# Token mixing block: attention, bidirectional delta-rule recurrence, pooling and output projection

A Trainium2 kernel in Tile, and a series of changes to it. Each change is traced through the code, then its result is given.

The kernel processes the tokens of two sequences in blocks of 512 and tiles of 128. Phase 1 projects each block with matmuls on fp16 high and low parts, convolves it, takes the norms of queries and keys, transposes keys and values, and computes the gates; intermediate results go to DRAM tiles such as `KX`, `KV` and `VT`. Phase 2 prepares gates, pooling and rotary queries and keys, `deltanet` runs the triangular factors and the two-directional recurrence, and phase 3 does attention and the output projection. TensorE writes PSUM tiles whose tags are bank names chosen in rotation by `bank`, while ScalarE and VectorE evacuate them and GpSimd works on tiles in SBUF. Tile derives all semaphores from the traced accesses, and each tag's number of buffers limits how far the stages overlap.

## The inputs

The reference program's inputs, by name, type and shape:

~~~text
x_prompt: float32 [1, 2048, 1024]
x_sample: float32 [1, 512, 1024]
norm_w: float32 [1, 1024]
w_in: float32 [1, 1024, 3088]
sgu_w: float32 [1, 4, 128, 128]
sgu_b: float32 [1, 4, 128]
conv_w: float32 [1, 5, 768]
a_log: float32 [1, 2, 4]
dt_bias: float32 [1, 2, 4]
dn_norm_w: float32 [1, 64]
q_norm_w: float32 [1, 64]
k_norm_w: float32 [1, 64]
pool_w: float32 [1, 4, 64, 64]
pool_scale: float32 [1, 256]
w_out: float32 [1, 1024, 1024]
~~~

## The kernel

This version passes the check below. Parts that the changes do not touch are left out, as marked.

~~~python
from contextlib import ExitStack
import concourse.bass as bass
import concourse.tile as tile
from concourse import mybir
from concourse._compat import with_exitstack
F32 = mybir.dt.float32
F16 = mybir.dt.float16
I32 = mybir.dt.int32
AF = mybir.ActivationFunctionType
ALU = mybir.AluOpType
AX = mybir.AxisListType
PSUM = bass.MemoryType.PSUM
DRAM = bass.MemoryType.DRAM
WS = 256.0
IWS = 1.0 / WS
MS = 1.0 / 16.0
EPS = 1e-6
KSC = 16.0
SSC = 8.0
DSC = 16.0
KNOW = False
EARLY = 4
RP = 500000
NAA = 3
MAGIC = float(0x5F3759DF)
class Trunk:
    BANKS = dict(A=("a0", "a1"), B=("b0", "b1"), C=("c",), D=("d0", "d1"), E=("e",),
                 S=("a0", "a1", "b1"), O=("b0",), M=("c", "d1", "d0"), X=("e",), P=("a0", "a1", "e"),
                 AA=("a0", "a1", "d0"), NA=("a0", "a1"), B0=("b0", "b1", "c", "e"), S0=("a0", "a1"), M0=("c", "b1"), X0=("e",),
                 M2=("c", "d1"), X1=("e", "d0"), X2=("e", "d0", "a0", "a1", "b1", "c"), S2=("a0", "a1", "b1"))
    def __init__(self, tc, NP, NS, ins, outs):
        self.tc, self.nc = tc, tc.nc
        self.I, self.O = ins, outs
# ... lines 34 to 40 left out
    def rsqrt_pool(self, pool, y, x, shape, tag):
        G, V = self.nc.gpsimd, self.nc.vector
        t = pool.tile(shape, F32, tag=tag + "_t", name=tag + "_t", bufs=2)
# ... lines 44 to 49 left out
    def rsqrt(self, pool, y, x, shape, tag):
        V = self.nc.vector
        t = pool.tile(shape, F32, tag=tag + "_t", name=tag + "_t", bufs=2)
        V.tensor_scalar(y.bitcast(I32), x.bitcast(I32), -0.5, MAGIC, op0=ALU.mult, op1=ALU.add)
        for _ in range(3):
            V.tensor_tensor(t, y, y, op=ALU.mult)
            V.scalar_tensor_tensor(t, t, -0.5, x, op0=ALU.mult, op1=ALU.mult)
            V.scalar_tensor_tensor(y, t, 1.5, y, op0=ALU.add, op1=ALU.mult)
    def pool(self, ctx, name, bufs=1, side="left"):
        p = ctx.enter_context(self.tc.tile_pool(name=name, bufs=bufs, side=side, reuse_waits="tile"))
        self.pools.append((name, p))
        return p
    def split3(self, parts, x, V=None):
        V = V or self.nc.vector
# ... lines 64 to 67 left out
    def bank(self, tag, shape, name):
        g = self.BANKS[tag]
        self.turn[tag] = self.turn.get(tag, -1) + 1
        return self.ps.tile(shape, F32, tag=g[self.turn[tag] % len(g)], name=name, bufs=1)
    def split_w(self, pool, src, cols, tag, stage=None):
        nc = self.nc
        t = pool.tile([128, 2, 8, cols], F16, tag=tag, name=tag)
# ... lines 75 to 80 left out
    def stage(self):
        return self.st.tile([128, 8, 128], F32, tag="wst", name="wst")
    def split_w_sb(self, t, w):
        nc = self.nc
        nc.scalar.activation(t[:, 0], w, AF.Copy, scale=WS)
        nc.vector.scalar_tensor_tensor(t[:, 1], w, WS, t[:, 0], op0=ALU.mult, op1=ALU.subtract)
# ... lines 87 to 101 left out
    def consts(self, ctx):
        tc, nc, I = self.tc, self.nc, self.I
        self.cp = cp = self.pool(ctx, "const")
        self.nw = cp.tile([128, 8], F32, name="nw")
        self.ident = cp.tile([128, 128], F32, name="ident")
        self.ps = ctx.enter_context(tc.tile_pool(name="psum", bufs=1, space=PSUM))
        self.dram = ctx.enter_context(tc.tile_pool(name="dram", bufs=1, space=DRAM))
        NB, NT = self.NB, self.NT
        d = self.dram
        self.XS = [d.tile([128, 2, 8, 512], F16, name=f"xs{b}") for b in range(NB)]
        self.KX = [d.tile([4, 3, 64, 4, 2, 128], F16, name=f"kx{b}") for b in range(NB)]
        self.KV = [d.tile([4, 128, 512], F32, name=f"kv{b}") for b in range(NB)]
        self.MIX = [[d.tile([128, 2, 512], F16, name=f"mix{b}_{f}") for f in range(8)] for b in range(NB)]
        self.DG = [d.tile([128, 1024], F32, name=f"dg{b}") for b in range(NB)]
        self.XL = [d.tile([128, 1024], F32, name=f"xl{b}") for b in range(NB)]
        self.OD = [d.tile([128, 4, 256], F32, name=f"od{b}") for b in range(NB)]
        self.AT = [[d.tile([128, 2, 512], F16, name=f"at{t}_{i}") for i in range(2)] for t in range(NT)]
        self.SZ = [[d.tile([128, 512], F32, name=f"sz{b}_{f}") for f in range(4)] for b in range(NB)]
        self.QS = [d.tile([2, 4, 64, 512], F16, name=f"qs{b}") for b in range(NB)]
        self.KS = [d.tile([2, 2, 64, 512], F16, name=f"ks{b}") for b in range(NB)]
        self.TT = [[d.tile([128, 2, 512], F16, name=f"tt{t}_{i}") for i in range(2)] for t in range(NT)]
        self.DIF = [[d.tile([128, 512], F32, name=f"dif{b}_{f}") for f in range(2)] for b in range(NB)]
        self.MXD = [[d.tile([128, 512], F32, name=f"mxd{b}_{f}") for f in range(2)] for b in range(NB)]
        self.VT = [d.tile([128, 4, 260], F16, name=f"vt{b}") for b in range(NB)]
        self.LCJ = cp.tile([128, NT, 8], F32, name="lcj")
        self.C16 = cp.tile([128, NT, 3, 8], F16, name="c16")
        self.EG = [cp.tile([128, NT, 4], F32, name=f"eg{i}") for i in range(2)]
        self.NEG = [cp.tile([128, NT, 4], F32, name=f"neg{i}") for i in range(2)]
        self.KDS = [cp.tile([128, NT, 4], F32, name=f"kds{i}") for i in range(2)]
        self.EGT = cp.tile([128, NT, 8], F32, name="egt")
        self.RQK = cp.tile([128, NT, 8], F32, name="rqk")
    def load(self, name, shape, src=None, pool=None):
        t = (pool or self.cp).tile(shape, F32, tag=name, name=name)
        self.nc.sync.dma_start(t, self.I[name] if src is None else src)
        return t
    def late_consts(self, p):
# ... lines 138 to 144 left out
        for i, n in enumerate(("negf", "negb")):
            t = cp.tile([128, 128], F16, tag=n + "h", name=n)
            nc.gpsimd.dma_start(t, I[n])
            self.neg.append(t)
        self.id16 = cp.tile([128, 128], F16, name="id16")
        nc.vector.tensor_copy(self.id16, self.ident)
        self.dnw = cp.tile([128, 1], F32, name="dnw")
# ... lines 152 to 154 left out
        self.sel = cp.tile([24, 8], F16, name="sel")
        nc.gpsimd.dma_start(self.sel, I["sel"])
    def phase1(self):
        tc, nc, I = self.tc, self.nc, self.I
        V, A, G, PE = nc.vector, nc.scalar, nc.gpsimd, nc.tensor
        NB = self.NB
        with ExitStack() as ctx:
            P = lambda n, b: self.pool(ctx, n, b, "right")
            xp, ho, sp, rp = P("x1", 5), P("h1o", 1), P("s1", 2), P("raw", 2)
            wp, he, ep, gp = P("w1", 1), P("h1e", 1), P("e1", 2), P("gt", 1)
            W, C = {}, {}
            def get_w(c, stage=None):
                if c not in W:
                    if c == "tm":
                        W[c] = self.split_w(wp, I["wtm"], 400, "wtm")
                    else:
                        W[c] = self.split_w(wp, I["wg1"][:, c * 128:(c + 1) * 128], 128, f"w1_{c}", stage)
                return W[c]
            def sgu_consts():
                C["w"] = sgu = gp.tile([128, 4, 128], F32, name="sgu")
                nc.sync.dma_start(sgu, I["sguT"])
                C["b"] = sgb = gp.tile([128, 2, 128], F32, name="sgb")
# ... lines 177 to 180 left out
            def row_sums(b):
                ss = sums[b] = sp.tile([128, 4], F32, tag="ssx", name="ssx")
                for tt in range(4):
                    t0 = b * 512 + tt * 128
                    xm = sp.tile([128, 1024], F32, tag="xm", name="xm")
                    nc.sync.dma_start(xm, I["x"][t0:t0 + 128, :])
                    A.activation(xm, xm, AF.Square, accum_out=ss[:, tt:tt + 1])
            def load_x(b):
                xt = []
                def load_xt(k):
                    if b == 0 and k > 4:
                        xk = ep.tile([128, 512], F32, tag="cv", name="xt") if k < 7 else \
                            ep.tile([128, 512], F32, tag="sq", name="xt", bufs=1)
                    else:
                        xk = xp.tile([128, 512], F32, tag="xt", name="xt")
                    nc.sync.dma_start(xk, I["xT"][k * 128:(k + 1) * 128, b * 512:(b + 1) * 512])
                    xt.append(xk)
                if b == 0:
                    r0 = rp.tile([128, 6, 516], F32, tag="raw", name="sq0")
                    x0 = rp.tile([128, 6, 516], F32, tag="raw", name="sq1")
# ... lines 201 to 217 left out
                    ss = sp.tile([128, 4], F32, tag="ss0", name="ss0")
# ... lines 219 to 226 left out
                r = sp.tile([128, 4], F32, tag="rx", name="rx")
# ... lines 228 to 232 left out
                xs = (ho if b % 2 else he).tile([128, 2, 8, 512], F16, tag="xs", name="xs")
                for k in range(8):
# ... lines 235 to 237 left out
                    if k == 3:
                        C["stt"], C["act"] = stt.ins, act.ins
                    (V if b == 0 and k % 2 else G).tensor_tensor(xs[:, 1, k, :], xt[k], xs[:, 0, k, :], op=ALU.subtract)
                nc.sync.dma_start(self.XS[b], xs)
                return xs
            def conv(b):
                raw = raws[b]
                sq_ps = self.bank("C", [128, 4, 4], "ssps")
                vs, keys = [], []
                for ct in range(6):
                    cv = ep.tile([128, 512], F32, tag="cv", name="cv")
# ... lines 249 to 252 left out
                    if ct < 4:
                        s, pair = 1 - ct // 2, ct % 2
                        dst = cv if s else ep.tile([128, 512], F32, tag=f"k{pair}", name="k", bufs=1)
# ... lines 256 to 258 left out
                        hl = ep.tile([128, 2, 512], F16, tag="hl", name="hl")
                        A.activation(hl[:, 0], dst, AF.Copy, scale=KSC)
                        V.scalar_tensor_tensor(hl[:, 1], dst, KSC, hl[:, 0], op0=ALU.mult, op1=ALU.subtract)
                        for par in range(2):
                            rows = slice(par * 64, par * 64 + 64)
                            for p in range(3):
                                nc.sync.dma_start(self.KX[b][:, p, :, par * 2 + pair, s, :].rearrange("t d f -> d t f"),
                                                  hl[rows, p % 2].rearrange("d (t f) -> d t f", t=4))
                        if not s:
                            continue
                        sq = ep.tile([128, 512], F32, tag="sq", name="sq", bufs=1)
                        A.activation(sq, dst, AF.Square)
                        for tt in range(4):
                            PE.matmul(sq_ps[:, tt, pair:pair + 3:2], sq[:, tt * 128:(tt + 1) * 128],
                                      self.ones2, start=True, stop=True)
                    else:
                        v = ep.tile([128, 512], F32, tag=f"v{ct}", name="v", bufs=1)
                        C["silu"] = A.activation(v, cv, AF.Silu).ins
                        vs.append(v)
                x8 = ep.tile([128, 4, 8], F32, tag="x8", name="x8")
                V.tensor_scalar(x8[:, :, 4:8], sq_ps, EPS, None, op0=ALU.add)
                kv = ep.tile([128, 4, 2, 4, 64], F32, tag="kv", name="kv", bufs=1)
                heads = lambda x: x.rearrange("p (a b) d -> p a b d", a=2)
                turned = lambda x: x.rearrange("p b a d -> p a b d")
                def turn(t2, parts):
                    tp = self.bank("B", [128, 2, 2, 2, 64], "tp")
                    for i in range(2):
                        for pr in range(2):
                            tt = 2 * t2 + i
                            PE.transpose(tp[:, i, pr].rearrange("p a d -> p (a d)"),
                                         parts[pr][:, tt * 128:(tt + 1) * 128], self.ident)
                    return tp
                for t2 in range(2):
                    tp = turn(t2, keys)
                    sq = ep.tile([128, 2, 4, 64], F32, tag="sq", name="sqk", bufs=1)
                    for i in range(2):
                        A.activation(heads(kv[:, 2 * t2 + i, 0]), turned(tp[:, i]), AF.Copy)
                    A.activation(sq.rearrange("p t h d -> p (t h d)"), tp.rearrange("p t b a d -> p (t b a d)"), AF.Square)
                    for i in range(2):
                        V.tensor_reduce(x8[:, 2 * t2 + i, 0:4].rearrange("p (a b) -> p b a", a=2),
                                        sq[:, i].rearrange("p (b a) d -> p b a d", b=2), axis=AX.X, op=ALU.add)
                V.tensor_scalar(x8[:, :, 0:4], x8[:, :, 0:4], EPS, None, op0=ALU.add)
                r8 = self.RQK[:, b * 4:b * 4 + 4, :]
                self.rsqrt(ep, r8, x8, [128, 4, 8], "r8")
                vsc = ep.tile([128, 4, 4], F32, tag="vsc", name="vsc")
                V.tensor_tensor(vsc, x8[:, :, 0:4], r8[:, :, 0:4], op=ALU.mult)
                V.tensor_scalar(r8[:, :, 4:8], r8[:, :, 4:8], 0.125, None, op0=ALU.mult)
                for tt in range(4):
                    if tt % 2 == 0:
                        tp = turn(tt // 2, vs)
                    V.tensor_tensor(heads(kv[:, tt, 1]), turned(tp[:, tt % 2]),
                                    vsc[:, tt, :].rearrange("p (a b) -> p a b", a=2).unsqueeze(3).to_broadcast([128, 2, 2, 64]),
                                    op=ALU.mult)
                nc.sync.dma_start(self.KV[b].rearrange("t p c -> p t c"), kv.rearrange("p t s h d -> p t (s h d)"))
            def qkv(b, xs):
                raw = rp.tile([128, 6, 516], F32, tag="raw", name="raw")
                raws[b] = raw
                for ct in range(6):
                    acc = self.bank("P", [128, 512], "acc")
                    self.mm_fm(acc, get_w(ct), xs)
                    A.activation(raw[:, ct, 2:514], acc, AF.Copy, scale=IWS)
                if b in self.first:
                    G.memset(raw[:, :, 0:2], 0.0)
                else:
                    G.tensor_copy(raw[:, :, 0:2], raws[b - 1][:, :, 512:514])
                    G.tensor_copy(raws[b - 1][:, :, 514:516], raw[:, :, 2:4])
                    conv(b - 1)
                if b in self.last:
                    G.memset(raw[:, :, 514:516], 0.0)
                    conv(b)
            def tmajor(b, xs):
                w = get_w("tm")
                av = ep.tile([128, 4, 256], F32, tag="av", name="av", bufs=1)
                vt = ep.tile([128, 4, 2, 130], F16, tag="vt", name="vt", bufs=1)
                G.memset(vt[:, :, :, 64:65], 1.0)
                G.memset(vt[:, :, :, 129:130], 0.0)
                for tt in range(4):
                    t = b * 4 + tt
                    acc = self.bank("P", [128, 512], "acct")
                    n = 0
                    for k in range(8):
                        for a, c in ((0, 0), (0, 1), (1, 0)):
                            PE.matmul(acc[:, 0:400], xs[:, a, k, tt * 128:(tt + 1) * 128], w[:, c, k, :],
                                      start=n == 0, stop=n == 23)
                            n += 1
                    A.activation(av[:, tt, :], acc[:, 0:256], AF.Copy, scale=IWS)
                    cv3 = acc[:, 256:384].rearrange("p (k d) -> p k d", k=2)
                    A.activation(vt[:, tt, :, 0:64], cv3, AF.Copy, scale=IWS)
                    V.scalar_tensor_tensor(vt[:, tt, :, 65:129], cv3, IWS, vt[:, tt, :, 0:64],
                                           op0=ALU.mult, op1=ALU.subtract)
                    A.activation(self.BA[:, t, :], acc[:, 384:400], AF.Copy, scale=IWS)
                nc.sync.dma_start(self.VT[b], vt.rearrange("p t k d -> p t (k d)"))
                sq = sp.tile([128, 16, 64], F32, tag="xm", name="sqa")
                A.activation(sq.rearrange("p a d -> p (a d)"), av.rearrange("p a d -> p (a d)"), AF.Square)
                s4 = sp.tile([128, 16], F32, tag="s4", name="s4")
                V.tensor_reduce(s4, sq, axis=AX.X, op=ALU.add)
                V.tensor_scalar(s4, s4, 1.0 / 64.0, EPS, op0=ALU.mult, op1=ALU.add)
                r4 = ep.tile([128, 16], F32, tag="r4", name="r4")
                self.rsqrt(ep, r4, s4, [128, 16], "r4")
                av3 = av.rearrange("p t (h d) -> p (t h) d", d=64)
                G.tensor_tensor(av3, av3, r4.unsqueeze(2).to_broadcast([128, 16, 64]), op=ALU.mult)
                return av
            def sgu_mix(b, av):
                for ft in range(2):
                    mx = self.bank("D", [128, 4, 128], "mx")
                    for tt in range(4):
                        for hh in range(2):
                            h = 2 * ft + hh
                            PE.matmul(mx[hh * 64:(hh + 1) * 64, tt, :], av[:, tt, h * 64:(h + 1) * 64],
                                      C["w"][:, h, :], start=True, stop=True)
                    t1 = ep.tile([128, 4, 128], F32, tag="sq", name="t1", bufs=1)
                    V.tensor_tensor(t1, mx, C["b"][:, ft:ft + 1, :].to_broadcast([128, 4, 128]), op=ALU.add)
                    nc.sync.dma_start(self.MXD[b][ft], t1.rearrange("p t i -> p (t i)"))
            self.BA = gp.tile([128, self.NT, 16], F32, name="ba")
            self.ones = gp.tile([128, 128], F32, name="ones")
# ... lines 374 to 376 left out
            early = ho.tile([128, 2, 8, 512], F16, tag="xs", name="early").bitcast(F32).rearrange(
# ... lines 378 to 396 left out
            with tc.issue_after(C["silu"]):
                self.gates(gp)
    def gates(self, p):
        tc, nc, I = self.tc, self.nc, self.I
        V, A, G, PE = nc.vector, nc.scalar, nc.gpsimd, nc.tensor
        n, ts = self.NT, slice(0, self.NT)
        sh = [128, n, 8]
        be, al = self.BA[:, ts, 0:8], self.BA[:, ts, 8:16]
        T = lambda name, shape: p.tile(shape, F32, tag=name, name=name)
        dt = T("dt", [128, 8])
        nc.sync.dma_start(dt, I["dt_bias"].rearrange("(o c) -> o c", o=1).to_broadcast([128, 8]))
        na = T("na", [128, 8])
        nc.sync.dma_start(na, I["a_log"].rearrange("(o c) -> o c", o=1).to_broadcast([128, 8]))
        A.activation(na, na, AF.Exp)
        b = T("b", sh)
        V.tensor_scalar(b, be, -80.0, -1.0, op0=ALU.max, op1=ALU.mult)
        A.activation(b, b, AF.Exp)
        V.tensor_scalar(b, b, 1.0, None, op0=ALU.add)
        V.reciprocal(b, b)
        xa, e, u, l = (T(name, sh) for name in ("xa", "e", "u", "l"))
        bc = lambda t: t.unsqueeze(1).to_broadcast(sh)
        V.tensor_tensor(xa, al, bc(dt), op=ALU.add)
        V.scalar_tensor_tensor(e, xa, -1.0, xa, op0=ALU.mult, op1=ALU.min)
        A.activation(e, e, AF.Exp)
        V.tensor_scalar(u, e, 1.0, None, op0=ALU.add)
        A.activation(l, u, AF.Ln)
        V.scalar_tensor_tensor(u, u, -1.0, e, op0=ALU.add, op1=ALU.subtract)
        V.tensor_tensor(l, l, u, op=ALU.subtract)
        V.scalar_tensor_tensor(l, xa, 0.0, l, op0=ALU.max, op1=ALU.add)
        g = l
        V.scalar_tensor_tensor(g, l, -1.0, bc(na), op0=ALU.mult, op1=ALU.mult)
        rk = self.RQK[:, ts, 0:4]
        rk2 = T("rk2", [128, n, 4])
        V.tensor_tensor(rk2, rk, rk, op=ALU.mult)
        lams = b
        V.tensor_tensor(lams.rearrange("p t (i h) -> p t i h", i=2), b.rearrange("p t (i h) -> p t i h", i=2),
                        rk2.unsqueeze(2).to_broadcast([128, n, 2, 4]), op=ALU.mult)
        lcj = self.LCJ[:, ts]
        V.tensor_scalar(lcj, lams, 1e-37, None, op0=ALU.max)
        ln = A.activation(lcj, lcj, AF.Ln).ins
        with tc.issue_after(ln):
            for i in range(2):
                lam = lams[:, :, i * 4:i * 4 + 4]
                for m, dst in ((self.mg[i], self.EG[i]), (self.lg[i], self.KDS[i])):
                    q = self.bank("D", [128, n, 4], "gq")
                    PE.matmul(q, m, g[:, :, i * 4:i * 4 + 4], start=True, stop=True)
                    A.activation(dst[:, ts], q, AF.Exp)
                q = self.bank("D", [128, n, 4], "gc")
                PE.matmul(q, self.mc[i], g[:, :, i * 4:i * 4 + 4], start=True, stop=True)
                V.tensor_tensor(lcj[:, :, i * 4:i * 4 + 4], lcj[:, :, i * 4:i * 4 + 4], q, op=ALU.subtract)
                c = T("c", [128, n, 4])
                V.tensor_copy(c, q)
                self.split3([self.C16[:, ts, k, i * 4:i * 4 + 4] for k in range(3)], c)
                V.tensor_scalar(self.EG[i][:, ts], self.EG[i][:, ts], 1.0 / (KSC * SSC), None, op0=ALU.mult)
                V.tensor_scalar(self.NEG[i][:, ts], self.EG[i][:, ts], -1.0, None, op0=ALU.mult)
                V.scalar_tensor_tensor(self.KDS[i][:, ts], self.KDS[i][:, ts], DSC, lam, op0=ALU.mult, op1=ALU.mult)
            q = self.bank("D", [128, n, 8], "gtot")
            PE.matmul(q.rearrange("p t c -> p (t c)"), self.ones, g.rearrange("p t c -> p (t c)"), start=True, stop=True)
            A.activation(self.EGT[:, ts], q, AF.Exp)
    SRC = ("bz0", "bz1", "QA", "QB", "C", "D", "cz0", "cz1", "dz0", "dz1", "au0", "au1", "az0", "az1")
    def fold(self):
        nc, I, G, PE, A = self.nc, self.I, self.nc.gpsimd, self.nc.tensor, self.nc.scalar
        self.late = []
        self.W2, self.folded, self.nw2 = {}, {}, 0
        bd = self.wp.tile([128, 2, 128], F32, name="bd")
        G.memset(bd, 0.0)
        for g in range(4):
            r = slice((g % 2) * 64, (g % 2) * 64 + 64)
            nc.sync.dma_start(bd[r, g // 2, r], I["pool_w"][g])
        self.bd = bd
    def weights(self, *names):
        nc, I, PE, A = self.nc, self.I, self.nc.tensor, self.nc.scalar
        off, src = 0, {}
        for n in self.SRC:
            wd = 64 if n in "CD" else 128
            src[n] = (off, wd)
            off += wd
        fold = {"C": (0, slice(0, 64), slice(64, 128)), "D": (0, slice(64, 128), slice(64, 128)),
                "E": (1, slice(0, 128), slice(0, 128))}
        for n in names:
            self.W2[n] = self.wp.tile([128, 2, 8, 128], F16, tag=f"w2_{self.nw2 % 5}", name="w2")
            self.nw2 += 1
            w = self.stage()
            if n in fold:
                ct, cs, cd = fold[n]
                dxt = self.stage().rearrange("p a b -> p (a b)")
                nc.sync.dma_start(dxt, I["wdxT"][ct * 128:ct * 128 + 128, :])
                m = cs.stop - cs.start
                for kh in range(2):
                    fp = self.bank("D", [128, 4, 128], "foldp")
                    for k in range(4):
                        PE.matmul(fp[:, k, 0:m], dxt[:, (kh * 4 + k) * 128:(kh * 4 + k) * 128 + 128], self.bd[:, ct, cs],
                                  start=True, stop=True)
                    A.activation(w[:, kh * 4:kh * 4 + 4, cd], fp[:, :, 0:m], AF.Copy)
            if n in src:
                o, wd = src[n]
                nc.sync.dma_start(w[:, :, 0:wd], I["wg2"][:, o:o + wd].rearrange("(k p) c -> p k c", p=128))
            self.split_w_sb(self.W2[n], w)
    def phase2(self, names, ep, shared, after=None):
        tc, nc, I = self.tc, self.nc, self.I
        V, A, G, PE = nc.vector, nc.scalar, nc.gpsimd, nc.tensor
        NB, W = self.NB, self.W2
        second = "QA" not in names
        tags = "A" if shared else "X"
        if not second:
            wp = self.wp
            qw = wp.tile([128, 4], F32, name="qw")
# ... lines 504 to 506 left out
            pedge = wp.tile([128, 2, 2, 8], F32, name="pedge")
            nc.sync.dma_start(pedge, I["pedge"])
            pinv = wp.tile([128, 2], F32, name="pinv")
            nc.sync.dma_start(pinv, I["pinv"])
            rexp, blk = [], wp.tile([128, 8], F32, name="blk")
            nc.sync.dma_start(blk, I["blk"])
            for h in (4, 2):
                rexp.append(wp.tile([3 * h, 128], F16, name=f"rexp{h}"))
                nc.gpsimd.dma_start(rexp[-1], I[f"rexp{h}"])
            self.psc = wp.tile([128, 2], F32, name="psc")
            nc.sync.dma_start(self.psc, I["pool_scale"].rearrange("(f p) -> p f", p=128))
        def tmp(name, bufs=4):
            return ep.tile([128, 528], F32, tag="tmp", name=name, bufs=bufs)
        def tmp512(name):
            return tmp(name, 4)[:, 0:512]
        pools = {}
        def gate(n, xs, dst, tags):
            acc = self.bank(tags, [128, 512], "accz")
            self.mm_fm(acc, W[n], xs)
            A.activation(dst, acc, AF.Tanh, scale=0.5 * IWS)
            V.scalar_tensor_tensor(dst, dst, 1.0, acc, op0=ALU.add, op1=ALU.mult)
        def norm_sums(sq, h):
# ... lines 529 to 532 left out
            s = ep.tile([128, 4, h], F32, tag=f"s{h}", name="s")
            V.tensor_scalar(s.rearrange("p t h -> p (t h)"), sb[:, 0:4 * h], 1.0 / 64.0, EPS, op0=ALU.mult, op1=ALU.add)
            r = ep.tile([128, 4, h], F32, tag=f"r{h}", name="r")
            self.rsqrt_pool(ep, r, s, [128, 4, h], f"r{h}")
            r16 = ep.tile([128, 4, 3, h], F16, tag=f"r16{h}", name="r16")
            self.split3([r16[:, :, i, :] for i in range(3)], r, G)
            return r16
        def norm_turn(r16, h):
            sb = self.bank("NA", [128, 512], "turned")
            for tt in range(4):
                PE.matmul(sb[0:3 * h, tt * 128:tt * 128 + 128], r16[:, tt].rearrange("p i h -> p (i h)"), self.id16,
                          start=True, stop=True)
            rt = ep.tile([12, 512], F16, tag="rt16", name="rt16", bufs=1)
            A.activation(rt[0:3 * h], sb[0:3 * h, :], AF.Copy)
            return rt
        def norm_spread(rt, h):
            rb = self.bank("NA", [128, 512], "rb")
            PE.matmul(rb, rexp[0 if h == 4 else 1], rt[0:3 * h], start=True, stop=True)
            return rb
# ... lines 552 to 557 left out
                def add(o, i, r, a, c, w):
                    n = 512 + 2 * w
                    j = 8 - w
                    G.tensor_tensor(o[r, j:j + n], i[r, j - a:j - a + n], i[r, j + c:j + c + n], op=ALU.add)
# ... lines 562 to 589 left out
        def rope_q(b, a, c, cs):
# ... lines 591 to 597 left out
            s = ep.tile([128, 2, 2, 512], F16, tag="qk16", name="q16", bufs=1)
# ... lines 599 to 602 left out
        def finish_k(b, kt, ks, rt, cs):
            with tc.high_priority(offset=4000000):
                rb = norm_spread(rt, 2)
                V.scalar_tensor_tensor(kt, kt, qw[:, 2:3], rb, op0=ALU.mult, op1=ALU.mult)
                V.scalar_tensor_tensor(ks, ks, qw[:, 3:4], rb, op0=ALU.mult, op1=ALU.mult)
            G.tensor_tensor(kt, kt, cs[:, 0], op=ALU.mult)
            G.tensor_tensor(ks, ks, cs[:, 1], op=ALU.mult)
            G.tensor_tensor(kt, kt, ks, op=ALU.add)
            s = ep.tile([128, 2, 2, 512], F16, tag="qk16", name="k16", bufs=1)[:, :, 0:1]
            A.activation(s[:, 0, 0], kt, AF.Copy)
            G.tensor_tensor(s[:, 1, 0], kt, s[:, 0, 0], op=ALU.subtract)
            store_qk(self.KS[b], s)
        late = self.late
        for b in range(NB):
# ... lines 617 to 619 left out
            for k in range(8):
                x = self.xp.tile([128, 2, 512], F16, tag="xs2", name="xs2", bufs=8)
# ... lines 622 to 650 left out
            def col(n):
                acc = self.bank("AA" if b < NAA else "A", [128, 512], "accq")
                self.mm_fm(acc, W[n], xs)
                return acc
            raw = [ep.tile([128, 528], F32, tag=f"raw{f}", name="rawp") for f in range(2)]
            q = [ep.tile([128, 512], F32, tag=f"q{i}", name="q", bufs=1) for i in range(2)]
            kt, ks = [ep.tile([128, 512], F32, tag=f"k{i}", name="k", bufs=1) for i in range(2)]
# ... lines 658 to 672 left out
            mid = {}
            def turn():
                with urgent():
                    mid["r"] = norm_turn(rq, 4)
# ... lines 677 to 692 left out
            cs = ep.tile([128, 2, 512], F32, tag="cs", name="cs", bufs=1)
            nc.sync.dma_start(cs, I["rope"][:, :, t0:t0 + 512])
            rope_q(b, q[0], q[1], cs)
            def k_sums(st={}, a=(b, kt, ks), sqk=sqk, cs=cs):
                with urgent():
                    st["r"] = norm_sums(sqk, 2)
                def turn():
                    with urgent():
                        st["r"] = norm_turn(st["r"], 2)
                late.extend([turn, lambda: finish_k(*a, st["r"], cs)])
            if KNOW:
                k_sums(st={})
            else:
                late.append(k_sums)
# ... lines 707 to 719 left out
    def phase3(self, kp, ap, post):
        tc, nc, I = self.tc, self.nc, self.I
        V, A, G, PE, NB = nc.vector, nc.scalar, nc.gpsimd, nc.tensor, self.NB
        with ExitStack() as ctx:
            wp, ep = self.pool(ctx, "wo"), self.pool(ctx, "e3", 2, "right")
            wo = []
            for k in range(8):
                t = wp.tile([128, 2, 1024], F16, name=f"wo{k}")
# ... lines 728 to 732 left out
            def w0(b):
                return "0" if b == 0 else "2" if b == self.NB - 1 else ""
            def load_q(b, h):
                qa = ap.tile([128, 512], F16, tag="qa", name="qa")
                qb = ap.tile([65, 512], F16, tag="qb", name="qb")
# ... lines 738 to 741 left out
            def row_max(seq, b, h):
# ... lines 743 to 746 left out
                mm = ap.tile([128, 4, nsc], F32, tag="mm", name="mm")
# ... lines 748 to 754 left out
                m16 = ap.tile([128, 4], F16, tag="m16", name="m16")
# ... lines 756 to 762 left out
            def attn(seq, b, h, nxt):
                s0, n, KA, KB, vt = seq
                nst, kv = n // 128, h // 2
                if h == 0:
                    ocs[b] = ap.tile([128, 4, 4, 64], F32, tag="oc", name="oc")
                oc = ocs[b]
                qa, qb = qs.pop((b, h))
                O = self.bank("O", [128, 4, 65], "O")
                for st in range(nst):
# ... lines 772 to 775 left out
                    e = ap.tile([128, 512], F32, tag="e", name="e", bufs=4)
                    A.activation(e, sp, AF.Exp)
                    next(nxt, None)
                    p = ap.tile([128, 2, 512], F16, tag="p", name="p", bufs=6)
# ... lines 780 to 787 left out
                rd = ap.tile([128, 4, 1], F32, tag="rd", name="rd")
# ... lines 789 to 794 left out
                for f in range(2):
                    sz = ap.tile([128, 512], F32, tag="sz3", name="sz3")
# ... lines 797 to 803 left out
            def outproj(b):
                mix = []
                for f in range(8):
                    m = ep.tile([128, 2, 512], F16, tag="mx3", name="mx3", bufs=16)
                    nc.sync.dma_start(m, self.MIX[b][f])
                    mix.append(m)
                for tt in range(4):
                    t0 = b * 512 + tt * 128
                    xr = ep.tile([128, 1024], F32, tag="xr", name="xr")
                    nc.sync.dma_start(xr, I["x"][t0:t0 + 128, :])
                    y = ep.tile([128, 1024], F32, tag="y", name="y")
# ... lines 815 to 826 left out
            def load_kv(s0, n):
                KA, KB = [], []
                vt = kp.tile([128, n // 512, 4, 2, 130], F16, tag=f"vt{s0}", name="vt3")
                for b in range(n // 512):
                    nc.sync.dma_start(vt[:, b].rearrange("p t k d -> p t (k d)"), self.VT[s0 // 512 + b])
                for kv in range(2):
                    ka = kp.tile([128, n], F16, tag=f"ka{s0}{kv}", name="ka")
                    kb = kp.tile([65, n], F16, tag=f"kb{s0}{kv}", name="kb")
# ... lines 835 to 888 left out
    def front(self, dp, dq):
        nc = self.nc
        V, A, G, PE = nc.vector, nc.scalar, nc.gpsimd, nc.tensor
        TTs = [dp.tile([128, 8, 128], F32, name=f"tt{d}") for d in range(2)]
        Tns = [dp.tile([128, 8, 64], F32, name=f"tn{d}") for d in range(2)]
# ... lines 894 to 896 left out
        def pre(t):
            grp = "B" if done else "B0"
            kx, ky = [dq.tile([128, 4, 2, 128], F16, tag=f"kx{i}", name="kx", bufs=2) for i in range(2)]
# ... lines 900 to 902 left out
            if t % 4 == 0:
# ... lines 904 to 907 left out
                st["ct"] = dq.tile([24, 512], F16, tag="ct", name="ct", bufs=1)
# ... lines 909 to 911 left out
            for d in range(2):
                gp = self.bank(grp, [128, 4, 128], "gp")
                PE.matmul(gp, self.id16, self.neg[d].unsqueeze(1).to_broadcast([128, 4, 128]), start=True, stop=False,
                          skip_group_check=True)
                dt = dq.tile([128, 4, 128], F32, tag="dt", name="dt", bufs=3)
                for u in range(4):
                    PE.matmul(gp[:, u, :], self.sel[:, d * 4 + u:d * 4 + u + 1].to_broadcast([24, 128]), ct,
                              start=False, stop=True, skip_group_check=True)
                for u in range(4):
                    A.activation(dt[:, u, :], gp[:, u, :], AF.Exp, bias=self.LCJ[:, t, d * 4 + u:d * 4 + u + 1])
                dts.append(dt)
            for d in range(2):
                nls.append(dp.tile([128, 4, 128], F32, tag="nl", name="nl", bufs=8 + 2 * EARLY))
# ... lines 925 to 936 left out
            for d in range(2):
                nl = nls[d]
                dg = dq.tile([128, 4, 32], F32, tag="dg", name="dg", bufs=2)
                for B in range(4):
                    r = slice(B * 32, B * 32 + 32)
                    if d == 0:
                        V.transpose(dg[r], nl[r, :, r])
                    else:
                        A.activation(dg[r], nl[r, :, r], AF.Copy)
                l0 = (t % 4 * 2 + d) * 16
                nc.sync.dma_start(self.DG[t // 4][l0:l0 + 16].rearrange("(u b) (r c) -> (b r) u c", u=4, r=32), dg)
                at = dq.tile([128, 2, 512], F16, tag="at16", name="at16", bufs=2)
                A.activation(at[:, 0], dts[d].rearrange("p u f -> p (u f)"), AF.Copy)
                G.tensor_tensor(at[:, 1], dts[d].rearrange("p u f -> p (u f)"), at[:, 0], op=ALU.subtract)
                nc.sync.dma_start(self.AT[t][d], at)
                st[t, d] = nl
        def lanes(tds):
            L = len(tds) * 16
            b = tds[0][0] // 4
            done.append(b)
            nf = dp.tile([128, 1056], F32, tag="lnl", name="lnl", bufs=1)
            xf = dp.tile([128, 1056], F32, tag="lx", name="lx", bufs=1)
# ... lines 959 to 965 left out
            def dot(out, x, y, shape):
                tmp = dp.tile([128, 1024], F32, tag="ltmp", name="ltmp", bufs=1)
# ... lines 968 to 980 left out
        def levels(t, d):
# ... lines 982 to 984 left out
            d32 = dp.tile([128, 8, 32], F32, tag=f"d32{d}", name="d32", bufs=1)
# ... lines 986 to 989 left out
            if d == 0:
                tnd = dp.tile([128, 8, 32], F32, tag="tnd", name="tnd", bufs=1)
# ... lines 992 to 1000 left out
            P = d
            for j in range(2):
                B = 2 * P + j
# ... lines 1004 to 1006 left out
            z1 = dp.tile([128, 8, 64], F32, tag=f"z{d}", name="z1", bufs=1)[:, :, 0:32]
# ... lines 1008 to 1032 left out
            z2 = dp.tile([128, 8, 64], F32, tag=f"z{d}", name="z2", bufs=1)
# ... lines 1034 to 1042 left out
            t16 = dp.tile([128, 2, 8, 128], F16, tag="tt16", name="tt16", bufs=1)
# ... lines 1044 to 1048 left out
    def recurrence(self, dp):
        nc = self.nc
        V, A, G, PE = nc.vector, nc.scalar, nc.gpsimd, nc.tensor
        S = {}
        done = {}
        def rec(t, d, seq):
            b, tt = t // 4, t % 4
            kx = dp.tile([128, 4, 2, 128], F16, tag="kx3", name="kx3", bufs=2)
            nc.sync.dma_start(kx.rearrange("p h s f -> p (h s f)"),
                              self.KX[b][tt, 0:2].rearrange("p d h s f -> (p d) (h s f)"))
            kv = dp.tile([128, 2, 4, 64], F32, tag="kv2", name="kv2", bufs=2)
            nc.sync.dma_start(kv.rearrange("p s h d -> p (s h d)"), self.KV[b][tt])
            at, TT = [dp.tile([128, 2, 4, 128], F16, tag=n, name=n, bufs=2) for n in ("at2", "tt2")]
            nc.sync.dma_start(at.rearrange("p i u f -> p i (u f)"), self.AT[t][d])
            nc.sync.dma_start(TT.rearrange("p i u f -> p i (u f)"), self.TT[t][d])
            kds = self.KDS[d][:, t, :].unsqueeze(2)
            k16 = dp.tile([128, 2, 4, 2, 64], F16, tag="kd16", name="kd16", bufs=2)
            G.tensor_tensor(k16[:, 0], kv[:, 0].unsqueeze(2).to_broadcast([128, 4, 2, 64]),
                            kds.unsqueeze(3).to_broadcast([128, 4, 2, 64]), op=ALU.mult)
            G.tensor_tensor(kv[:, 0], kv[:, 0], kds.to_broadcast([128, 4, 64]), op=ALU.mult)
            G.tensor_tensor(k16[:, 1], kv[:, 0].unsqueeze(2).to_broadcast([128, 4, 2, 64]), k16[:, 0], op=ALU.subtract)
            s = S.get((seq, d))
            up = self.bank("D", [128, 512], "up")
            ks = up.rearrange("p (q h d) -> p q h d", q=2, h=4)
            o = dp.tile([128, 4, 64], F32, tag="o", name="o", bufs=3)
            PAIRS = ((0, 0), (0, 1), (1, 0))
            each = lambda x: x.unsqueeze(2).to_broadcast([128, 4, 64])
            s2 = dp.tile([128, 4, 64], F32, tag=f"S{d}", name="S", bufs=2)
            if s is not None:
                s16 = dp.tile([128, 2, 4, 64], F16, tag=f"s16{d}", name="s16", bufs=1)
                A.activation(s16[:, 0], s, AF.Copy, scale=SSC)
                V.scalar_tensor_tensor(s16[:, 1], s, SSC, s16[:, 0], op0=ALU.mult, op1=ALU.subtract)
                for q in range(2):
                    for h in range(4):
                        for i in range(2):
                            PE.matmul(ks[:, q, h, :], kx[:, h, q, :], s16[:, i, h, :], start=i == 0, stop=i == 1)
                V.tensor_tensor(o, ks[:, 0], each(self.NEG[d][:, t, :]), op=ALU.mult)
                V.tensor_tensor(kv[:, 1], o, kv[:, 1], op=ALU.add)
                V.tensor_tensor(o, ks[:, 1], each(self.EG[d][:, t, :]), op=ALU.mult)
                G.tensor_tensor(s2, s, each(self.EGT[:, t, d * 4:d * 4 + 4]), op=ALU.mult)
            r = kv[:, 1]
            r16, v16 = [dp.tile([128, 2, 4, 64], F16, tag=n, name=n, bufs=2) for n in ("r16", "v16")]
            A.activation(r16[:, 0], r, AF.Copy, scale=DSC)
            V.scalar_tensor_tensor(r16[:, 1], r, DSC, r16[:, 0], op0=ALU.mult, op1=ALU.subtract)
            av, su = ks[:, 0], ks[:, 1]
            for h in range(4):
# ... lines 1095 to 1098 left out
            for h in range(4):
                for n, (a, c) in enumerate(PAIRS):
                    PE.matmul(su[:, h, :], k16[:, a, h].rearrange("p i d -> p (i d)"), v16[:, c, h, :], start=n == 0, stop=n == 2)
            if s is not None:
                V.scalar_tensor_tensor(s2, su, 1.0 / DSC ** 2, s2, op0=ALU.mult, op1=ALU.add)
            else:
                V.tensor_scalar(s2, su, 1.0 / DSC ** 2, None, op0=ALU.mult)
            S[seq, d] = s2
            for h in range(4):
                for n, (a, c) in enumerate(PAIRS):
                    PE.matmul(av[:, h, :], at[:, a, h, :], v16[:, c, h, :], start=n == 0, stop=n == 2)
            if s is not None:
                V.scalar_tensor_tensor(o, av, 1.0 / DSC, o, op0=ALU.mult, op1=ALU.add)
            else:
                V.tensor_scalar(o, av, 1.0 / DSC, None, op0=ALU.mult)
            second = t in done
            if second:
                ol = dp.tile([128, 4, 64], F32, tag="ol", name="ol", bufs=1)
# ... lines 1117 to 1121 left out
        def post(dp, b):
            ob = dp.tile([128, 4, 4, 64], F32, tag="ob", name="ob", bufs=1)
            nc.sync.dma_start(ob.rearrange("p t h d -> p t (h d)"), self.OD[b])
            m = dp.tile([128, 4, 4], F32, tag="om", name="om", bufs=2)
            for i in range(2):
                sq = dp.tile([128, 8, 64], F32, tag="szb", name="osq", bufs=1)
# ... lines 1128 to 1133 left out
            s = dp.tile([128, 4, 4], F32, tag="os", name="os", bufs=2)
# ... lines 1135 to 1138 left out
            for f in range(2):
                sz = dp.tile([128, 512], F32, tag="szb", name="szb", bufs=1)
# ... lines 1141 to 1148 left out
    def deltanet(self, fp, rp):
# ... lines 1150 to 1167 left out
        for i, b in enumerate(order):
# ... lines 1169 to 1171 left out
            for t, m in ((0, EARLY), (2, 4)):
                while nxt and len(nxt) > 4 - m:
                    pre(nxt.pop(0))
                for d in range(2):
                    levels(4 * b + t, d)
            ready.add(b)
            go = True
            while go:
                go = False
                for r in recs:
                    if r and r[0][0] // 4 in ready:
                        with tc.high_priority(offset=RP) if r[0][1] and not r[0][2] else ExitStack():
                            step(*r.pop(0))
                        go = True
        return post
    def store_mix(self, pool, b, f, y, scale, shared=False):
        nc = self.nc
        if shared:
            m = pool.tile([128, 2, 2, 512], F16, tag="qk16", name="mixs", bufs=1)[:, 0]
        else:
            m = pool.tile([128, 2, 512], F16, tag="mixs", name="mixs", bufs=2)
        nc.scalar.activation(m[:, 0], y, AF.Copy, scale=scale * MS)
        nc.vector.scalar_tensor_tensor(m[:, 1], y, scale * MS, m[:, 0], op0=ALU.mult, op1=ALU.subtract)
        nc.sync.dma_start(self.MIX[b][f], m)
def host_arrays(np, inp):
    g = {k: np.asarray(v) for k, v in inp.items()}
    xp, xs = g["x_prompt"][0], g["x_sample"][0]
    NP, NS = xp.shape[0], xs.shape[0]
# ... lines 1200 to 1249 left out
    out["rexp4"] = np.tile(blk[:, 0:4].T, (3, 1))
    out["rexp2"] = np.tile(blk[:, 4:6].T, (3, 1))
    out["sel"] = np.tile(np.eye(8, dtype=f4), (3, 1))
# ... lines 1253 to 1256 left out
    ang = np.tile(ang.reshape(32, n), (4, 1))
# ... lines 1258 to 1260 left out
def kernel(**inputs):
# ... lines 1262 to 1268 left out
    ins = {k: nc.dram_tensor("in_" + k, a.shape, _mybir.dt.from_np(a.dtype), kind="ExternalInput").ap()
           for k, a in arrays.items()}
    outs = [nc.dram_tensor(n, (s, 1024), F32, kind="ExternalOutput").ap() for n, s in (("y_prompt", NP), ("y_sample", NS))]
# ... lines 1272 to 1276 left out
~~~

## The check

Each version is built for the chip and then run in the instruction-level simulator with its race detector on. The run must end, and the outputs must be finite and agree with the reference within bounds. A version can fail by a data race (a PSUM bank conflict among them), a semaphore race, a deadlock, NaN or inf, wrong values, a read of memory that it has not written, or a refusal by the build. The simulator fills memory that was never written with NaN and refuses most reads of bytes that still belong to an earlier tile. Tile gives a tile its slot at its first write; tiles of one tag take their slots in the order in which the code first writes them, while other ready work may be reordered; a deadlock over slots is found when the kernel is built.

## Change 1, to the kernel above

~~~diff
--- before.py
+++ after.py
@@ -18,9 +18,7 @@
 KSC = 16.0
 SSC = 8.0
 DSC = 16.0
-KNOW = False
 EARLY = 4
-RP = 500000
 NAA = 3
 MAGIC = float(0x5F3759DF)
 class Trunk:
@@ -700,10 +698,7 @@
                     with urgent():
                         st["r"] = norm_turn(st["r"], 2)
                 late.extend([turn, lambda: finish_k(*a, st["r"], cs)])
-            if KNOW:
-                k_sums(st={})
-            else:
-                late.append(k_sums)
+            late.append(k_sums)
             pools[b] = raw
             for f in range(2):
                 if b in self.first:
@@ -1073,7 +1068,8 @@
             o = dp.tile([128, 4, 64], F32, tag="o", name="o", bufs=3)
             PAIRS = ((0, 0), (0, 1), (1, 0))
             each = lambda x: x.unsqueeze(2).to_broadcast([128, 4, 64])
-            s2 = dp.tile([128, 4, 64], F32, tag=f"S{d}", name="S", bufs=2)
+            if s is None:
+                S[seq, d] = dp.tile([128, 4, 64], F32, tag=f"S{seq}{d}", name="S", bufs=1)
             if s is not None:
                 s16 = dp.tile([128, 2, 4, 64], F16, tag=f"s16{d}", name="s16", bufs=1)
                 A.activation(s16[:, 0], s, AF.Copy, scale=SSC)
@@ -1085,7 +1081,7 @@
                 V.tensor_tensor(o, ks[:, 0], each(self.NEG[d][:, t, :]), op=ALU.mult)
                 V.tensor_tensor(kv[:, 1], o, kv[:, 1], op=ALU.add)
                 V.tensor_tensor(o, ks[:, 1], each(self.EG[d][:, t, :]), op=ALU.mult)
-                G.tensor_tensor(s2, s, each(self.EGT[:, t, d * 4:d * 4 + 4]), op=ALU.mult)
+                G.tensor_tensor(s, s, each(self.EGT[:, t, d * 4:d * 4 + 4]), op=ALU.mult)
             r = kv[:, 1]
             r16, v16 = [dp.tile([128, 2, 4, 64], F16, tag=n, name=n, bufs=2) for n in ("r16", "v16")]
             A.activation(r16[:, 0], r, AF.Copy, scale=DSC)
@@ -1100,10 +1096,9 @@
                 for n, (a, c) in enumerate(PAIRS):
                     PE.matmul(su[:, h, :], k16[:, a, h].rearrange("p i d -> p (i d)"), v16[:, c, h, :], start=n == 0, stop=n == 2)
             if s is not None:
-                V.scalar_tensor_tensor(s2, su, 1.0 / DSC ** 2, s2, op0=ALU.mult, op1=ALU.add)
+                V.scalar_tensor_tensor(s, su, 1.0 / DSC ** 2, s, op0=ALU.mult, op1=ALU.add)
             else:
-                V.tensor_scalar(s2, su, 1.0 / DSC ** 2, None, op0=ALU.mult)
-            S[seq, d] = s2
+                V.tensor_scalar(S[seq, d], su, 1.0 / DSC ** 2, None, op0=ALU.mult)
             for h in range(4):
                 for n, (a, c) in enumerate(PAIRS):
                     PE.matmul(av[:, h, :], at[:, a, h, :], v16[:, c, h, :], start=n == 0, stop=n == 2)
@@ -1175,14 +1170,12 @@
                 for d in range(2):
                     levels(4 * b + t, d)
             ready.add(b)
-            go = True
-            while go:
-                go = False
-                for r in recs:
-                    if r and r[0][0] // 4 in ready:
-                        with tc.high_priority(offset=RP) if r[0][1] and not r[0][2] else ExitStack():
-                            step(*r.pop(0))
-                        go = True
+            while True:
+                go = [r for r in recs if r and r[0][0] // 4 in ready]
+                if len(go) <= (i == len(order) - 2):
+                    break
+                for r in sorted(go, key=lambda r: -len(r))[:2] if i == len(order) - 1 else go:
+                    step(*r.pop(0))
         return post
     def store_mix(self, pool, b, f, y, scale, shared=False):
         nc = self.nc
~~~

The change removes KNOW and RP, keeps each recurrence state in one tile per seq and d that is updated in place of alternating s2 tiles, and rewrites the loop in deltanet that picks steps from recs. Two things are to be checked: whether every read of the old state s precedes its in-place scaling, and whether the new loop runs every step of recs in an order the slots allow.

In `rec`, a chain's first step finds `s` None, puts a new tile in `S[seq, d]` and fills it with `V.tensor_scalar(S[seq, d], su, ...)`. In every later step the ScalarE copy into `s16[:, 0]` and the Vector operation into `s16[:, 1]` read `s` above `G.tensor_tensor(s, s, ...)`, and the state matmuls read `s16`. Tile sees these accesses on one tile: the GpSimd write waits for both reads, the Vector update of `s` waits for that write, and the next step's reads wait for the update.

The tag `f"S{seq}{d}"` serves one tile per chain, so no step waits for a state slot however chains interleave. Two sequences and two directions take 4 x 1024 bytes, as two tags with two buffers did.

At `i == len(order) - 2` the loop may leave one chain with ready steps. At the last `i` the bound is 0, so it breaks only when no head is in `ready`, the old loop's end condition. `pop(0)` keeps each chain's order. Every other `dp` tile that the printed lines of `rec` use, and the bank tile `up`, is allocated in the same step, so a slot that a step waits for belongs to code traced earlier, which does not depend on that step. `KNOW` was False, so `late.append(k_sums)` was already the branch taken.

Verdict: it passes the check.

Result: the version passed the check.

## Change 2, to the kernel above

~~~diff
--- before.py
+++ after.py
@@ -242,7 +242,7 @@
                 return xs
             def conv(b):
                 raw = raws[b]
-                sq_ps = self.bank("C", [128, 4, 4], "ssps")
+                sq_ps = self.bank("C", [128, 4, 8], "ssps")
                 vs, keys = [], []
                 for ct in range(6):
                     cv = ep.tile([128, 512], F32, tag="cv", name="cv")
@@ -264,52 +264,37 @@
                             for p in range(3):
                                 nc.sync.dma_start(self.KX[b][:, p, :, par * 2 + pair, s, :].rearrange("t d f -> d t f"),
                                                   hl[rows, p % 2].rearrange("d (t f) -> d t f", t=4))
-                        if not s:
-                            continue
                         sq = ep.tile([128, 512], F32, tag="sq", name="sq", bufs=1)
                         A.activation(sq, dst, AF.Square)
                         for tt in range(4):
-                            PE.matmul(sq_ps[:, tt, pair:pair + 3:2], sq[:, tt * 128:(tt + 1) * 128],
+                            PE.matmul(sq_ps[:, tt, s * 4 + pair:s * 4 + pair + 3:2], sq[:, tt * 128:(tt + 1) * 128],
                                       self.ones2, start=True, stop=True)
                     else:
                         v = ep.tile([128, 512], F32, tag=f"v{ct}", name="v", bufs=1)
                         C["silu"] = A.activation(v, cv, AF.Silu).ins
                         vs.append(v)
                 x8 = ep.tile([128, 4, 8], F32, tag="x8", name="x8")
-                V.tensor_scalar(x8[:, :, 4:8], sq_ps, EPS, None, op0=ALU.add)
-                kv = ep.tile([128, 4, 2, 4, 64], F32, tag="kv", name="kv", bufs=1)
-                heads = lambda x: x.rearrange("p (a b) d -> p a b d", a=2)
-                turned = lambda x: x.rearrange("p b a d -> p a b d")
-                def turn(t2, parts):
-                    tp = self.bank("B", [128, 2, 2, 2, 64], "tp")
-                    for i in range(2):
-                        for pr in range(2):
-                            tt = 2 * t2 + i
-                            PE.transpose(tp[:, i, pr].rearrange("p a d -> p (a d)"),
-                                         parts[pr][:, tt * 128:(tt + 1) * 128], self.ident)
-                    return tp
-                for t2 in range(2):
-                    tp = turn(t2, keys)
-                    sq = ep.tile([128, 2, 4, 64], F32, tag="sq", name="sqk", bufs=1)
-                    for i in range(2):
-                        A.activation(heads(kv[:, 2 * t2 + i, 0]), turned(tp[:, i]), AF.Copy)
-                    A.activation(sq.rearrange("p t h d -> p (t h d)"), tp.rearrange("p t b a d -> p (t b a d)"), AF.Square)
-                    for i in range(2):
-                        V.tensor_reduce(x8[:, 2 * t2 + i, 0:4].rearrange("p (a b) -> p b a", a=2),
-                                        sq[:, i].rearrange("p (b a) d -> p b a d", b=2), axis=AX.X, op=ALU.add)
-                V.tensor_scalar(x8[:, :, 0:4], x8[:, :, 0:4], EPS, None, op0=ALU.add)
+                V.tensor_scalar(x8, sq_ps, EPS, None, op0=ALU.add)
                 r8 = self.RQK[:, b * 4:b * 4 + 4, :]
                 self.rsqrt(ep, r8, x8, [128, 4, 8], "r8")
                 vsc = ep.tile([128, 4, 4], F32, tag="vsc", name="vsc")
                 V.tensor_tensor(vsc, x8[:, :, 0:4], r8[:, :, 0:4], op=ALU.mult)
                 V.tensor_scalar(r8[:, :, 4:8], r8[:, :, 4:8], 0.125, None, op0=ALU.mult)
                 for tt in range(4):
-                    if tt % 2 == 0:
-                        tp = turn(tt // 2, vs)
-                    V.tensor_tensor(heads(kv[:, tt, 1]), turned(tp[:, tt % 2]),
+                    kv = ep.tile([128, 2, 4, 64], F32, tag="kv", name="kv")
+                    tp = self.bank("B", [128, 2, 2, 2, 64], "tp")
+                    for pr in range(2):
+                        PE.transpose(tp[:, 0, pr].rearrange("p a d -> p (a d)"), keys[pr][:, tt * 128:(tt + 1) * 128], self.ident)
+                    for pr in range(2):
+                        PE.transpose(tp[:, 1, pr].rearrange("p a d -> p (a d)"),
+                                     vs[pr][:, tt * 128:(tt + 1) * 128], self.ident)
+                    A.activation(kv[:, 0].rearrange("p (a b) d -> p a b d", a=2),
+                                 tp[:, 0].rearrange("p b a d -> p a b d"), AF.Copy)
+                    V.tensor_tensor(kv[:, 1].rearrange("p (a b) d -> p a b d", a=2),
+                                    tp[:, 1].rearrange("p b a d -> p a b d"),
                                     vsc[:, tt, :].rearrange("p (a b) -> p a b", a=2).unsqueeze(3).to_broadcast([128, 2, 2, 64]),
                                     op=ALU.mult)
-                nc.sync.dma_start(self.KV[b].rearrange("t p c -> p t c"), kv.rearrange("p t s h d -> p t (s h d)"))
+                    nc.sync.dma_start(self.KV[b][tt], kv.rearrange("p s h d -> p (s h d)"))
             def qkv(b, xs):
                 raw = rp.tile([128, 6, 516], F32, tag="raw", name="raw")
                 raws[b] = raw
@@ -325,7 +310,8 @@
                     conv(b - 1)
                 if b in self.last:
                     G.memset(raw[:, :, 514:516], 0.0)
-                    conv(b)
+                    with tc.issue_after(C["exp"]) if "exp" in C else ExitStack():
+                        conv(b)
             def tmajor(b, xs):
                 w = get_w("tm")
                 av = ep.tile([128, 4, 256], F32, tag="av", name="av", bufs=1)
~~~

The change computes key square sums in conv by matmul into a wider sq_ps, transposes keys and values together per tt, stores KV per tt, and wraps one conv call in a conditional issue_after. Two things are to be checked: whether the columns of sq_ps match the head order that x8 and r8 are read in, and whether keys, vs and kv keep their slots until their last reads.

For `ct` 0 and 1, `s` is 1; for `ct` 2 and 3, `s` is 0. The slice `s * 4 + pair:s * 4 + pair + 3:2` names columns `pair` and `pair + 2` for keys, and 4 more for queries. The removed reduction put half `a` of `pair` at index `2a + pair`, the same two columns. All eight columns are written before `V.tensor_scalar(x8, sq_ps, ...)`. Each slice is one matmul with `start=True, stop=True`; the Trainium skill's page "PSUM — Partial Sum Buffer" says such a start clears bits, not data, so neighbouring columns survive.

`keys` and `vs` sit in single-buffer tags, and their last readers are the transposes at `tt` 3. Those need a `tp` bank, freed by the ScalarE copy and the Vector multiply of an earlier `tt`; the multiply needs `vsc`, which comes from `sq_ps`. All of that precedes them in the same `conv`, so no circle forms.

`kv` is 2048 bytes in `ep`'s two buffers, 4096 against 8192, and a slot is free again once its tile is stored. An instruction in `C["exp"]` would already be traced, so the added edge points backward; without the key, `ExitStack()` adds nothing.

Verdict: it passes the check.

Result: the version passed the check.

## Change 3, to the kernel above

~~~diff
--- before.py
+++ after.py
@@ -1085,7 +1085,7 @@
                 V.tensor_tensor(o, ks[:, 0], each(self.NEG[d][:, t, :]), op=ALU.mult)
                 V.tensor_tensor(kv[:, 1], o, kv[:, 1], op=ALU.add)
                 V.tensor_tensor(o, ks[:, 1], each(self.EG[d][:, t, :]), op=ALU.mult)
-                G.tensor_tensor(s2, s, each(self.EGT[:, t, d * 4:d * 4 + 4]), op=ALU.mult)
+                G.tensor_tensor(s, s, each(self.EGT[:, t, d * 4:d * 4 + 4]), op=ALU.mult)
             r = kv[:, 1]
             r16, v16 = [dp.tile([128, 2, 4, 64], F16, tag=n, name=n, bufs=2) for n in ("r16", "v16")]
             A.activation(r16[:, 0], r, AF.Copy, scale=DSC)
~~~

The change makes the GpSimd multiply by EGT in rec write its product to s instead of s2. Two things are to be checked: whether the copies of s into s16 read s before the multiply overwrites it, and whether every operand of the later V.scalar_tensor_tensor(s2, su, 1.0 / DSC ** 2, s2, ...) has been written when it is read.

When `s` is not None, `A.activation(s16[:, 0], s, ...)` and `V.scalar_tensor_tensor(s16[:, 1], s, SSC, s16[:, 0], ...)` both stand above the GpSimd line. Tile orders the new write of `s` after these two reads, so `s16` receives the unscaled state and the first place holds.

`s2` is a new tile in every step, with tag `f"S{d}"` and two buffers. A chain's first step fills it by `V.tensor_scalar(s2, su, ...)`, which reads only `su`. In the second step that tile is `s`, and the new `s2` likely takes the other slot. The product with `EGT` now lands in `s`, and the first write of `s2` is the output of `V.scalar_tensor_tensor(s2, su, 1.0 / DSC ** 2, s2, ...)`, which also takes `s2` as its addend.

That addend is 1024 bytes per partition that this tile has never written; on a slot's first use they still belong to an earlier tile. The read is refused. A chip would add the leftover bytes to the scaled `su`, and the state decayed in that step would not reach `S[seq, d]`.

Verdict: it reads memory that it has not written, or goes out of bounds.

Result: the version read memory that it had not written, or went out of bounds.

~~~text
RuntimeError: Attempt to read data for sbuf tensor S_5766 (id: 636) accessed memory that's potentially conflicting with
  - raw_2117 (line 314, 
~~~
